# A change to a kernel

A Trainium2 kernel in raw Bass for eight cores. Each change is traced through the code before it is run; then its result is given, and at the end why.

## The inputs

From the reference program:

~~~python
D_MODEL = 2048
BATCH = 8
SEQ = 2048
DEPTH = 4
CHUNK = 64
QBLK = 128
EPS = 1e-6
A_HEADS = 8
A_NOPE = 128
A_ROPE = 64
A_VDIM = 128
A_QLORA = 512
A_KVLORA = 256
ROPE_THETA = 10000.0
B_HEADS = 8
B_HDIM = 128
B_PREV = 8
B_BAND = (B_PREV + 1) * CHUNK
REL_CLIP = 128
SG_WIDTH = D_MODEL
SG_GROUPS = 8
SG_LEN = 128
A_WIDTH = A_HEADS * A_VDIM
B_WIDTH = B_HEADS * B_HDIM
AB_WIDTH = A_WIDTH + B_WIDTH
AB_IN = A_QLORA + A_KVLORA + A_ROPE + 3 * B_WIDTH + AB_WIDTH
N_EVEN = (DEPTH + 1) // 2
N_ODD = DEPTH // 2
kernel_name = "hybrid_mla_bandattn_gmlp_sandwich_adaln"
def setup_inputs(seed: int = 0) -> dict:
    key = jax.random.key(seed)
    ks = jax.random.split(key, 20)
    f32 = jnp.float32
    nrm = lambda k, shp, s: jax.random.normal(k, shp, f32) * s
    return {
        "x": nrm(ks[0], (BATCH, SEQ, D_MODEL), 1.0),
        "c": nrm(ks[1], (BATCH, D_MODEL), 1.0),
        "w_mod": nrm(ks[2], (DEPTH, D_MODEL, 3 * D_MODEL), 0.5 * D_MODEL ** -0.5),
        "b_mod": nrm(ks[3], (DEPTH, 3 * D_MODEL), 0.01),
        "g_pre": 1.0 + nrm(ks[4], (DEPTH, D_MODEL), 0.05),
        "g_post": 1.0 + nrm(ks[5], (DEPTH, D_MODEL), 0.05),
        "ab_w_in": nrm(ks[6], (N_EVEN, D_MODEL, AB_IN), D_MODEL ** -0.5),
        "a_g_q": 1.0 + nrm(ks[7], (N_EVEN, A_QLORA), 0.05),
        "a_w_uq": nrm(ks[8], (N_EVEN, A_QLORA, A_HEADS * (A_NOPE + A_ROPE)), A_QLORA ** -0.5),
        "a_g_kv": 1.0 + nrm(ks[9], (N_EVEN, A_KVLORA), 0.05),
        "a_w_ukv": nrm(ks[10], (N_EVEN, A_KVLORA, A_HEADS * (A_NOPE + A_VDIM)), A_KVLORA ** -0.5),
        "b_rel_bias": nrm(ks[11], (N_EVEN, B_HEADS, 2 * REL_CLIP + 1), 0.5),
        "ab_w_out": nrm(ks[12], (N_EVEN, AB_WIDTH, D_MODEL), AB_WIDTH ** -0.5),
        "sg_w_in": nrm(ks[13], (N_ODD, D_MODEL, 3 * SG_WIDTH), D_MODEL ** -0.5),
        "sg_ln_g": 1.0 + nrm(ks[14], (N_ODD, SG_WIDTH), 0.05),
        "sg_ln_b": nrm(ks[15], (N_ODD, SG_WIDTH), 0.01),
        "sg_w_s": nrm(ks[16], (N_ODD, SG_GROUPS, SG_LEN, SG_LEN), 0.5 * SG_LEN ** -0.5),
        "sg_b_s": 1.0 + nrm(ks[17], (N_ODD, SG_GROUPS, SG_LEN), 0.05),
        "sg_w_out": nrm(ks[18], (N_ODD, SG_WIDTH, D_MODEL), SG_WIDTH ** -0.5),
    }
~~~

## The kernel

This version passes the check below. Parts that the changes do not touch are left out, as marked.

~~~python
import numpy as np
from contextlib import ExitStack
import concourse.bass as bass
import concourse.mybir as mybir
from concourse.bass_utils import run_bass_kernel_spmd
F32 = mybir.dt.float32
BF16 = mybir.dt.bfloat16
AF = mybir.ActivationFunctionType
ALU = mybir.AluOpType
AX = mybir.AxisListType
S = 2048
D = 2048
# ... lines 13 to 15 left out
class Sema:
# ... lines 17 to 22 left out
    def up(self, key, by=1):
        self.n += by
        self.values[key] = self.n
        return by
    def also(self, key):
        self.values[key] = self.n
    def at(self, key):
        return self.values.get(key, 0) if self.first else self.values[key]
# ... lines 31 to 33 left out
        self.seen = {}
    def wait_ge(self, sema, key, less=0):
        v = sema.at(key) - less
        if v > self.seen.get(sema.name, 0):
            self.seen[sema.name] = v
            self.e.wait_ge(sema.h, v)
class Banks:
# ... lines 41 to 44 left out
        self.sema = sema
        self.held = {}
    def put(self, b, key):
        old = self.held.get(b)
        self.held[b] = key
        self.of[key] = b
        if old is None or self.first:
            return self.sema["mm"], "start"
        return self.sema[self.out[old]], ("out", old)
    def at(self, key):
        return self.of.get(key, 0) if self.first else self.of[key]
    def taken(self, key, sema):
        self.out[key] = sema.name
        sema.also(("out", key))
class Slabs:
    def __init__(self):
        self.held = {}
    def put(self, buf, key):
        old = self.held.get(buf)
        self.held[buf] = key
        return "start" if old is None else ("done", old)
# ... lines 66 to 82 left out
SLAB = slab_plan()
MODS = {-1: [(0, 1), (0, 0)], 0: [(0, 2), (1, 1), (1, 0)], 1: [(1, 2), (2, 1), (2, 0)], 2: [(2, 2), (3, 1), (3, 0)], 3: [(3, 2)]}
MOD_STEPS = 18
IN_SLABS = (("bq0", "bq", 0, 832), ("bq1", "bq", 4, 1344), ("bk0", "bk", 0, 1856), ("bk1", "bk", 4, 2368),
# ... lines 87 to 93 stand in the diff
    j, k = divmod(s - 1, 11)
    return range(MOD_STEPS * j + 2 * k, MOD_STEPS * j + 2 * k + 2) if 0 <= j < len(MODS[stage]) and k < 9 else range(0)
MOD_FROM = 2
MOD_EVERY = 19
def odd_step(stage, k):
    j, s = divmod(k - MOD_FROM, MOD_EVERY)
    return MOD_STEPS * j + s if k >= MOD_FROM and j < len(MODS[stage]) and s < 16 else None
# ... lines 101 to 114 left out
def attn_items():
    items = []
    for p in range(8):
        for g in range(4):
            tiles = []
            if p < 4:
                for kt in range(4 * g + 4):
                    c0 = 0 if kt < 4 * g else (kt - 4 * g) * 128
                    tiles.append((p, g, kt, c0, 512 - c0, 8 if kt >= 4 * g else -1))
            else:
                for u in range(8):
                    if 4 * g - 4 + u >= 0:
                        c0 = 0 if u < 4 else 128 * (u - 4)
# ... lines 128 to 131 left out
ITEMS = attn_items()
PAIR_AT = [[it[0] for it in ITEMS].index(p) for p in range(8)]
LA = 3
TURN = 3
def score_banks():
    at = []
    side = 1
    for p, g, kt, c0, N, u, last, final in ITEMS:
# ... lines 140 to 167 left out
def program(tables):
    nc = bass.Bass("TRN2", target_bir_lowering=False)
    def din(name, shape, dt=F32):
        return nc.dram_tensor(name, list(shape), dt, kind="ExternalInput").ap()
    def dscr(name, shape, dt):
        return nc.dram_tensor(name, list(shape), dt).ap()
# ... lines 174 to 182 left out
    a_w_uq = din("a_w_uq", [2, 512, 1536])
# ... lines 184 to 187 left out
    crep = din("crep", [128, 16])
    ab_w_out = din("ab_w_out", [2, D, D])
    sg_w_in = din("sg_w_in", [2, D, 6144])
    lng_col = din("lng_col", [128, 32])
    lnb_col = din("lnb_col", [128, 32])
    sg_w_s = din("sg_w_s", [2, 8, 128, 128])
# ... lines 194 to 200 stand in the diff
    XB = dscr("XB", [S, D], F32)
# ... lines 202 to 208 stand in the diff
    BK = dscr("BK", [8, 128, S], BF16)
# ... lines 210 to 216 stand in the diff
            return es.enter_context(nc.sbuf_tensor(name, list(shape), dt))
        A = sb("A", [128, 16 * 2048], BF16)
        A3 = A[:].rearrange("p (k t) -> p k t", t=2048)
        AR = sb("AR", [128, 142 * 512], BF16)
        WB = [AR[:, 8192 * i:8192 * (i + 1)] for i in range(4)]
        V2 = AR[:, 32768:40960]
# ... lines 223 to 243 left out
        def H(i):
            return SL[i // 2][:, (i % 2) * 2048:(i % 2) * 2048 + 2048]
        def H32(i):
            return H(i).bitcast(F32)
        def Fs(j):
            return SL[j].bitcast(F32)
        def bank(b):
            return PS[:, b * 512:(b + 1) * 512]
        def mc(kind):
            return mcol[:, 16 * kind:16 * kind + 16]
        mrows = AR[0:32, 72400:72656].bitcast(F32)
        ident32 = AR[0:32, 72336:72400].bitcast(F32)
        def wview(key, nkc, ncols):
# ... lines 257 to 263 stand in the diff
            return AR[:, 69632 + 256 * (t % 2):69632 + 256 * (t % 2) + 256].bitcast(F32)
        rot = AR[:, 70144:70400].bitcast(F32)
        def vst(s):
            return AR[:, 65536 + 516 * s:65536 + 516 * s + 516].rearrange("p (h c) -> p h c", c=129)
# ... lines 268 to 275 left out
        def pair(p, what, n=4096):
# ... lines 277 to 280 left out
        def hqr(p):
            return pair(p, "qr").rearrange("p (h t) -> p h t", t=2048)
# ... lines 283 to 317 left out
        def sema(name):
            semas[name] = Sema(es, nc, name, tables)
            return semas[name]
        mm = sema("mm")
        mm.values["start"] = 0
        act_done = sema("act_done")
        dve_done = sema("dve_done")
        pool_done = sema("pool_done")
        ld_const = sema("ld_const")
        ld_ident = sema("ld_ident")
        ld_col = sema("ld_col")
        ld_w = [sema("ld_w%d" % i) for i in range(4)]
        ld_mod = [sema("ld_mod%d" % i) for i in range(7)]
        ld_blk = [sema("ld_blk%d" % i) for i in range(3)]
        ld_cst = [sema("ld_cst%d" % i) for i in range(2)]
        st_v = [sema("st_v%d" % i) for i in range(7)]
        ld_v = {2: sema("ld_v2"), 3: sema("ld_v3")}
        st_row = sema("st_row")
# ... lines 336 to 342 stand in the diff
        ld_bs = sema("ld_bs")
        st_ug = [sema("st_ug%d" % i) for i in range(3)]
        ld_ug = [sema("ld_ug%d" % i) for i in range(2)]
        banks = Banks(tables, semas)
        def w_sema(key):
            return ld_w[SLAB[key]]
        def block_in(stage, i):
            return ld_blk[i % 3] if stage % 2 == 1 and stage > 0 else ld_mod[i % mring(stage)]
        def eslot(key):
            name, l, i = key
            return i % 7 if name in ("va", "bv") else FM_AT.get((name, i), i % 4)
        def xbuf(n, t):
            return Fs(6) if n < 0 and t % 3 == 2 else Fs(3 + t % 3)
        def yrow(t):
            return Fs((1, 2, 6)[t % 3])
        def hring(n):
            return 4 if n < 0 else 3
# ... lines 360 to 366 stand in the diff
            def b6():
                turn["b6"] += 1
                return (turn["b6"] - 1) % 6
# ... lines 370 to 375 left out
            def nfm():
                turn["fm"] += 1
                return 4 * ((turn["fm"] - 1) % 2)
            def transposes(n, t):
                pe.wait_ge(dve_done, ("h", n, t))
                for q in range(2):
                    pe.wait_ge(*banks.put(6 + q, ("tr", n, t, q)))
                    tp = bank(6 + q).bitcast(BF16)
                    for j in range(8):
                        fc = 8 * q + j
                        ins = e.transpose(tp[:, j * 128:(j + 1) * 128], hrow(n, t)[:, fc * 128:(fc + 1) * 128], identb[:])
                    ins.then_inc(mm.h, mm.up(("tr", n, t, q)))
# ... lines 388 to 390 left out
            def out_stage(l):
                for u, (t, cg) in enumerate(OUT_UNITS):
# ... lines 393 to 402 left out
                    for kc in range(16):
                        ins = e.matmul(bank(b), A3[:, kc, t * 128:(t + 1) * 128], wv[:, kc, :], start=kc == 0, stop=kc == 15)
# ... lines 405 to 416 left out
            def fm_block(key, nkc, lhs, rhs):
                b0 = nfm()
                for tg in range(4):
                    pe.wait_ge(*banks.put(b0 + tg, key + (tg,)))
                for kc in range(nkc):
                    for tg in range(4):
                        ins = e.matmul(bank(b0 + tg), lhs(kc), rhs(kc, tg), start=kc == 0, stop=kc == nkc - 1)
                        if kc == nkc - 1:
                            ins.then_inc(mm.h, mm.up(key + (tg,)))
            def tokens_A(kc, tg):
                return A3[:, kc, tg * 512:(tg + 1) * 512]
            def start_sum(j):
# ... lines 429 to 431 left out
                for c in range(16):
                    ins = e.matmul(bank(j)[:, c:c + 1], macc(-1)[:, c * 128:(c + 1) * 128], onesf[:, 0:1], start=True, stop=True)
# ... lines 434 to 444 left out
            def lowrank_units(l, units):
                for t, name in units:
# ... lines 447 to 457 left out
                    for kc in range(16):
                        ins = e.matmul(bank(b)[:, 0:n], A3[:, kc, t * 128:(t + 1) * 128], wv[:, kc, :], start=kc == 0, stop=kc == 15)
# ... lines 460 to 463 left out
            def lowrank_turn(l, t):
# ... lines 465 to 468 left out
                pe.wait_ge(*banks.put(b, key))
                tp = bank(b).bitcast(BF16)
                for j in range(7):
                    ins = e.transpose(tp[:, j * 128:(j + 1) * 128], tq(t)[:, j * 128:(j + 1) * 128], identb[:])
                ins.then_inc(mm.h, mm.up(key))
# ... lines 474 to 490 left out
            def even_projection(l):
                lowrank(l)
                w = ("ukv", l)
                wkv = wview(w, 2, 2048)
                wkv4 = wkv.rearrange("p k (h c) -> p k h c", c=256)
# ... lines 496 to 502 stand in the diff
                                 lambda kc, tg: cn[:, 4 + kc, tg * 512:(tg + 1) * 512])
                    elif name == "va":
                        b0 = nfm()
                        for i in range(4 * h, 4 * h + 4):
                            t, half = i // 2, i % 2
                            b = b0 + i % 4
                            key = ("va", l, i)
                            pe.wait_ge(*banks.put(b, key))
                            for kc in range(2):
                                ins = e.matmul(bank(b), cn[:, 4 + kc, t * 128:(t + 1) * 128], wkv4[:, kc, 4 * half:4 * half + 4, 128:256],
                                               start=kc == 0, stop=kc == 1)
# ... lines 514 to 525 stand in the diff
                    w = (name, l)
                    wv = wview(w, 16, 512)
                    pe.wait_ge(w_sema(w), w)
                    if even_final(l, s) is not None:
                        mod_sum(l, even_final(l, s))
                    if fam in ("bq", "bk"):
                        cb = s % 4
                        fm_block((fam, l, blk0 + cb), 16, lambda kc: wv[:, kc, cb * 128:(cb + 1) * 128], tokens_A)
                    else:
                        for t in range(4 * (s % 4), 4 * (s % 4) + 4):
                            b = nb()
                            key = (fam, l, 16 * blk0 + t)
                            pe.wait_ge(*banks.put(b, key))
                            for kc in range(16):
                                ins = e.matmul(bank(b), A3[:, kc, t * 128:(t + 1) * 128], wv[:, kc, :], start=kc == 0, stop=kc == 15)
                            ins.then_inc(mm.h, mm.up(key))
                    if s % 4 == 3:
                        mm.also(("done", w))
            def attention(l):
                opened = {}
                for step in range(STEPS):
                    if step < len(ITEMS):
                        p, g, kt, c0, N, u, last, final = ITEMS[step]
                        q0 = g * 512 + c0
                        for k in range(SCORE_AT[step][1]):
                            pe.wait_ge(*banks.put(SCORE_AT[step][0] + k, ("s", l, step, k)))
                        ld = ld_pair[p % 2]
                        pe.wait_ge(ld["q"], (l, p))
                        pe.wait_ge(ld["k"], (l, p))
                        for h in range(2):
                            ins = e.matmul(sbank(step)[:, h, 0:N], hk(p)[:, h, kt * 128:(kt + 1) * 128], hq(p)[:, h, q0:q0 + N],
# ... lines 557 to 562 stand in the diff
                        ins.then_inc(mm.h, mm.up(("s", l, step)))
                    if LA <= step < len(ITEMS) + LA:
                        it = step - LA
                        p, g, kt, c0, N, u, last, final = ITEMS[it]
                        if u == 8 or 0 <= u < 4:
                            pe.wait_ge(pool_done, ("mask", l, it))
                        else:
                            pe.wait_ge(act_done, ("p", l, it))
                        pe.wait_ge(ld_pair[p % 2]["v"], (l, p))
                        for qt in range(c0 // 128, (c0 + N) // 128):
                            for h in range(2):
# ... lines 574 to 576 left out
                                if fresh:
                                    pe.wait_ge(*banks.put(ob, ("ob", l, p, g, ob)))
                                    opened[ob] = (p, g)
                                c = qt * 128 - c0
                                ins = e.matmul(regions(ob)[:, r % 3, :], pt(it)[:, h, c:c + 128], hv(p)[:, kt, h, :],
                                               start=fresh, stop=kt == 4 * g + qt, skip_group_check=True)
                        ins.then_inc(mm.h, mm.up(("pv", l, it)))
# ... lines 584 to 587 left out
                    if turned_at(step) is not None:
                        p, g = turned_at(step)
                        pe.wait_ge(pool_done, ("yg", l, p, g, 2))
                        pe.wait_ge(*banks.put(3, ("ytr", l, p, g)))
                        tp = bank(3).bitcast(BF16)
                        for h in range(2):
                            for qt in range(4):
                                ins = e.transpose(tp[:, (4 * h + qt) * 128:(4 * h + qt + 1) * 128], ytok(g)[:, qt, h, :], identb[:])
                        ins.then_inc(mm.h, mm.up(("ytr", l, p, g)))
            def odd_projection(l):
                tick = 0
                k = 0
                for fc in range(16):
                    cg, cb = fc // 4, fc % 4
                    for kind, tg in fc_units(fc):
# ... lines 603 to 610 left out
                        for kc in range(16):
                            ins = e.matmul(bank(b), wv[:, kc, cb * 128:(cb + 1) * 128], A3[:, kc, tg * 512:(tg + 1) * 512],
# ... lines 613 to 626 left out
            def spatial_turn(l):
                pe.wait_ge(dve_done, ("wsmask", l))
                for half in range(2):
# ... lines 630 to 632 left out
                    for j in range(4):
                        ins = e.matmul(bank(b)[:, j * 128:(j + 1) * 128], wsb[:, half * 4 + j, :], identb[:], start=True, stop=True)
# ... lines 635 to 881 left out
        def dve_program(e):
# ... lines 883 to 944 left out
            def take_fm(key):
                s = eslot(key)
                for tg in range(4):
                    if on_dve(key, tg):
                        k = key + (tg,)
                        dve.wait_ge(mm, k)
                        dve.wait_ge(st_e[s], key, less=16)
# ... lines 952 to 954 left out
            def mod_step(stage, i):
# ... lines 956 to 960 left out
                if k < 16:
                    if k == 0:
                        dve.wait_ge(act_done, "csF")
                        if j > 0 and stage < 0:
                            dve.wait_ge(mm, ("mcol", 0))
                        elif j > 0:
                            dve.wait_ge(st_row, MODS[stage][j - 1])
# ... lines 968 to 973 stand in the diff
                        e.scalar_tensor_tensor(acc, src, csF[:, k:k + 1], acc, ALU.mult, ALU.add
                                               ).then_inc(dve_done.h, dve_done.up(("mk", stage, j, k)))
            def start_scale():
                dve.wait_ge(mm, ("mcol", 0))
                e.tensor_tensor(mc(1), bank(0)[:, 0:16], first_t[:, 0:16], ALU.add).then_inc(dve_done.h, dve_done.up("scale"))
                banks.taken(("mcol", 0), dve_done)
# ... lines 980 to 982 left out
            def start_shift():
                dve.wait_ge(mm, ("mcol", 1))
                e.tensor_tensor(mc(0), bank(1)[:, 0:16], first_t[:, 16:32], ALU.add).then_inc(dve_done.h, dve_done.up("col0"))
                banks.taken(("mcol", 1), dve_done)
            def mod_finish(stage, j):
# ... lines 988 to 991 left out
                for c in range(4):
                    key = ("mod", l, kind, c)
                    dve.wait_ge(mm, ("mod", l, kind, 3))
                    e.tensor_tensor(acc[:, c * 512:(c + 1) * 512], bank(banks.at(key))[0:1, :], mblock(stage, i)[0:1, c * 512:(c + 1) * 512],
                                    ALU.add).then_inc(dve_done.h, dve_done.up(("mk", stage, j, 16)))
# ... lines 997 to 1005 left out
                else:
                    e.tensor_tensor(acc, acc, mblock(stage, i + 1)[0:1, :], ALU.mult).then_inc(dve_done.h, dve_done.up(("mk", stage, j, 17)))
                dve_done.also(("row", l, kind))
            def lowrank(l, t):
# ... lines 1010 to 1016 left out
                e.tensor_tensor(rot, kv[:, 256:384], cst(t), ALU.mult).then_inc(dve_done.h, dve_done.up(("erot", l, t)))
                dve.wait_ge(dve_done, ("erec", l, t))
                e.tensor_scalar(tq(t)[:, 512:768], kv[:, 0:256], est[:, c + 5:c + 6], None, ALU.mult
# ... lines 1020 to 1027 stand in the diff
                key = ("etr", l, t)
                tp = bank(banks.at(key)).bitcast(BF16)
                dve.wait_ge(mm, key)
                if l > 0:
                    dve.wait_ge(dve_done, ("h", l - 1, 15))
                for k0, n, g_t, g0 in ((0, 4, gq_t, i * 4), (4, 2, gkv_t, i * 2)):
                    e.tensor_tensor(cn[:, k0:k0 + n, t * 128:(t + 1) * 128],
                                    tp[:, k0 * 128:(k0 + n) * 128].rearrange("p (k t) -> p k t", t=128),
                                    g_t[:, g0:g0 + n].unsqueeze(2).broadcast_to([128, n, 128]), ALU.mult
# ... lines 1037 to 1052 stand in the diff
                    dve.wait_ge(mm, key)
                    dve.wait_ge(st_v[s], key, less=16)
                    e.tensor_copy(vst(s)[:, :, 0:128], bank(banks.at(key)).rearrange("p (h c) -> p h c", c=128)
                                  ).then_inc(dve_done.h, dve_done.up(("e", key)))
                    banks.taken(key, dve_done)
            def turned_key(l):
                wv1 = wview(("kv", l), 16, 384)
                dve.wait_ge(w_sema(("kv", l)), ("kv", l))
# ... lines 1061 to 1063 left out
            def even_projection(l):
# ... lines 1065 to 1084 left out
                lowrank_take(l, 15)
                ones = AR[:, 65536:65536 + 3612].rearrange("p (h c) -> p h c", c=129)[:, :, 128:129]
                dve.wait_ge(mm, ("tr", l - 1, 14, 1))
# ... lines 1088 to 1098 stand in the diff
                    elif name == "va":
# ... lines 1100 to 1106 stand in the diff
                        mod_finish(l, even_final(l, s))
                    if fam in ("bq", "bk"):
                        take_fm((fam, l, blk0 + s % 4))
                    elif fam == "bv":
                        for t in range(4 * (s % 4), 4 * (s % 4) + 4):
                            take_values(("bv", l, 16 * blk0 + t))
                    for i in even_slot(l, s):
                        mod_step(l, i)
            def attention(l):
                for step in range(STEPS):
# ... lines 1117 to 1123 left out
                    if step < len(ITEMS):
                        p, g, kt, c0, N, u, last, final = ITEMS[step]
                        if 3 <= u < 8:
                            nb_, b0 = (min(256, N), 0) if u >= 4 else (128, 256)
                            dve.wait_ge(mm, ("s", l, step))
                            dve.wait_ge(dve_done, ("bt", l, p))
                            e.tensor_tensor(sbank(step)[:, :, 0:nb_], sbank(step)[:, :, 0:nb_], bt(p)[:, :, b0:b0 + nb_], ALU.add
                                            ).then_inc(dve_done.h, dve_done.up(("bias", l, step)))
# ... lines 1132 to 1273 left out
        def pool_program(e):
            pool = Engine(e)
            slabs = Slabs()
            def slab(key):
                kind, l = key[0], key[1]
                i = l // 2
                b = SLAB[key]
                pool.wait_ge(mm, slabs.put(b, key))
                def load(src, nkc, ncols, width=None):
                    view = WB[b][:, 0:nkc * (width or ncols)].rearrange("p (k c) -> p k c", c=width or ncols)
                    e.dma_start(out=view[:, :, 0:ncols], in_=src.rearrange("(k p) c -> p k c", p=128)
                                ).then_inc(ld_w[b].h, ld_w[b].up(key, 16))
                if kind == "q":
                    load(ab_w_in[i][:, 0:512], 16, 512)
                elif kind == "kv":
                    load(ab_w_in[i][:, 512:832], 16, 320, 384)
# ... lines 1290 to 1298 stand in the diff
                    load((ab_w_out if l % 2 == 0 else sg_w_out)[i][:, cg * 512:(cg + 1) * 512], 16, 512)
                elif kind in ("u", "g", "v"):
                    c0 = {"u": 0, "v": 2048, "g": 4096}[kind] + key[2] * 512
                    load(sg_w_in[i][:, c0:c0 + 512], 16, 512)
                else:
                    c0 = [col for name, fam, blk0, col in IN_SLABS if name == kind][0]
                    load(ab_w_in[i][:, c0:c0 + 512], 16, 512)
# ... lines 1306 to 1316 left out
            def mod_block(stage, i):
# ... lines 1318 to 1327 left out
                elif k == 16:
                    e.dma_start(out=mblock(stage, i)[0:1, :], in_=b_mod[l:l + 1, kind * 2048:(kind + 1) * 2048]
                                ).then_inc(sem_.h, sem_.up((stage, i), 16))
                else:
# ... lines 1332 to 1342 stand in the diff
                slab((IN_SLABS[3][0], l))
                for s in range(-1, 40):
                    for i in even_slot(l, s + 1):
                        if i >= 3:
# ... lines 1347 to 1356 stand in the diff
                            pool.wait_ge(pool_done, prev)
                            prev = None
                        if u == 8:
                            pool.wait_ge(act_done, ("p", l, step))
                            e.memset(pt(step)[64:128, :, 0:64], 0.0).then_inc(pool_done.h, pool_done.up(("mask", l, step)))
                            mask = ("mask", l, step)
                        elif 0 <= u < 4:
                            pool.wait_ge(act_done, ("p", l, step))
                            e.memset(pt(step)[0:64, :, N - 64:N], 0.0).then_inc(pool_done.h, pool_done.up(("mask", l, step)))
                            mask = ("mask", l, step)
                        if p == 7 and g == 0 and last:
                            pool.wait_ge(mm, ("pair", l, 5))
                            slab(("out", l, 1))
                            slab(("out", l, 2))
                    if step >= LA and closes(ITEMS[step - LA]) is not None:
                        p, g = ITEMS[step - LA][0:2]
                        ob = closes(ITEMS[step - LA])
                        r0, r1 = 3 * ob, min(3 * ob + 3, 8)
                        prev = ("yg", l, p, g, ob)
                        pool.wait_ge(pool_done, mask)
                        if p == 0 and g == 0:
                            pool.wait_ge(st_e[1], ("gt", l, 61))
                            pool.wait_ge(st_e[2], ("gt", l, 62))
# ... lines 1380 to 1433 left out
        def sp_program(e):
# ... lines 1435 to 1465 left out
            def load_x(n, t):
                if n >= 1:
                    sp.wait_ge(st_x[t % 3], (n - 1, t))
# ... lines 1469 to 1471 left out
            def load_cst(l, t):
                if t >= 2:
                    sp.wait_ge(dve_done, ("erot", l, t - 2))
                e.dma_start(out=cst(t), in_=ropect[t * 128:(t + 1) * 128, :]).then_inc(ld_cst[t % 2].h, ld_cst[t % 2].up((l, t), 16))
# ... lines 1476 to 1485 stand in the diff
                sp.wait_ge(done, ("e", key))
                c = AR[:, 65536 + 516 * s:65536 + 516 * s + 516]
                e.dma_start(out=dst[t * 128:(t + 1) * 128, half * 516:(half + 1) * 516], in_=c).then_inc(st_v[s].h, st_v[s].up(key, 16))
            def even_projection(l):
                if l > 0:
                    for t in range(16):
                        load_cst(l, t)
                    sp.wait_ge(st_x[1], (l - 1, 13))
                    sp.wait_ge(act_done, ("x2", l - 1, 13))
# ... lines 1495 to 1505 stand in the diff
                    name, fam, blk0, c0 = IN_SLABS[s // 4]
                    if even_final(l, s) is not None:
                        mod_row(*MODS[l][even_final(l, s)])
                    if fam in ("bq", "bk"):
                        store_fm((fam, l, blk0 + s % 4))
                    for t in range(4 * (s % 4), 4 * (s % 4) + 4):
                        if fam == "bv":
                            store_values(("bv", l, 16 * blk0 + t), BV, t, blk0)
                        elif fam == "gt":
# ... lines 1515 to 1517 left out
                            e.dma_start(out=GT[t * 128:(t + 1) * 128, blk0 * 512:(blk0 + 1) * 512], in_=H(12 + k)[:, 0:512]
                                        ).then_inc(st_e[k].h, st_e[k].up(key, 16))
# ... lines 1520 to 1522 left out
            def stored(key):
                sem_ = st_v if key[0] in ("va", "bv") else st_e
                sp.wait_ge(sem_[eslot(key)], key)
            def pair_loads(l, p):
                ld = ld_pair[p % 2]
                h = 2 * p if p < 4 else 2 * p - 8
                names = ("qn", "kn", "va") if p < 4 else ("bq", "bk", "bv")
                src_q, src_k, src_v = (QN, KN, VA) if p < 4 else (BQ, BK, BV)
                if p >= 2:
                    sp.wait_ge(mm, ("pair", l, p - 2))
                    sp.wait_ge(pool_done, ("yg", l, p - 2, 3, 2))
# ... lines 1534 to 1540 stand in the diff
                    sp.wait_ge(mm, ("done", ("gt3", l)))
                if p >= 4:
                    e.dma_start(out=bt(p)[:, :, 0:256], in_=tb4[l // 2, h:h + 2].rearrange("h p c -> p h c")
                                ).then_inc(ld["b"].h, ld["b"].up((l, p), 16))
                    e.dma_start(out=bt(p)[:, :, 256:384], in_=tb3[l // 2, h:h + 2].rearrange("h p c -> p h c")
                                ).then_inc(ld["b"].h, ld["b"].up((l, p), 16))
                for i in range(2):
                    stored((names[0], l, h + i))
                    stored((names[1], l, h + i))
                e.dma_start(out=hq(p), in_=src_q[h:h + 2].rearrange("h p t -> p h t")).then_inc(ld["q"].h, ld["q"].up((l, p), 16))
                e.dma_start(out=hk(p), in_=src_k[h:h + 2].rearrange("h p t -> p h t")).then_inc(ld["k"].h, ld["k"].up((l, p), 16))
                for i in range(25, 32):
                    stored((names[2], l, i))
# ... lines 1554 to 1567 stand in the diff
                            ).then_inc(ld["g"].h, ld["g"].up((l, p), 16))
            def attention(l):
                for p in range(2, 8):
                    pair_loads(l, p)
            def out_stage(l):
                if l + 1 < DEPTH:
                    columns(l + 1)
                if l % 2 == 0:
                    sp.wait_ge(mm, ("pair", l, 6))
                    sp.wait_ge(pool_done, ("yg", l, 6, 3, 2))
# ... lines 1578 to 1582 left out
                else:
# ... lines 1584 to 1587 left out
                    sp.wait_ge(pool_done, ("sp", l, 15, 3))
# ... lines 1589 to 1679 left out
def _host_inputs(inputs, b):
# ... lines 1681 to 1684 left out
        return np.ascontiguousarray(np.asarray(v, dtype=f).reshape(-1, 128).T)
    def cols(m):
        return np.ascontiguousarray(np.concatenate([col(m[l]) for l in range(m.shape[0])], axis=1))
# ... lines 1688 to 1695 left out
    tb3 = np.empty((2, 8, 128, 128), dtype=f)
    tb3[:, :, 0:64, :] = TB[:, :, :, 128:256]
    tb3[:, :, 64:128, :] = TB[:, :, :, 64:192]
    crep = np.ascontiguousarray(np.broadcast_to(tab[:, :, 256].reshape(1, 16), (128, 16)), dtype=f)
    half = 32
# ... lines 1701 to 1706 stand in the diff
        "x": x, "ccol": col(c), "first_col": first,
        "w_mod": inputs["w_mod"], "b_mod": inputs["b_mod"],
        "g_pre": inputs["g_pre"], "g_post": inputs["g_post"],
        "ab_w_in": inputs["ab_w_in"], "gq_col": cols(np.asarray(inputs["a_g_q"])), "a_w_uq": inputs["a_w_uq"],
        "gkv_col": cols(np.asarray(inputs["a_g_kv"])), "a_w_ukv": inputs["a_w_ukv"],
# ... lines 1712 to 1718 stand in the diff
def kernel(**inputs):
    inputs = {k: np.asarray(v) for k, v in inputs.items()}
    if DEPTH not in _NC:
# ... lines 1722 to 1735 left out
~~~

## The check

Each version is built for the chip and then run in the instruction-level simulator with its race detector on. The run must end, and the outputs must be finite and agree with the reference within bounds. A version can fail by a data race, a semaphore race, a deadlock, NaN or inf, wrong values, a read of memory that it has not written, or a refusal by the build. The simulator fills memory that was never written with NaN and refuses most reads of bytes that still belong to an earlier tile.

## Change 1, to the kernel above

~~~diff
--- before.py
+++ after.py
@@ -87,7 +87,9 @@
             ("bv0", "bv", 0, 2880), ("bv1", "bv", 1, 3392),
             ("gt0", "gt", 0, 3904), ("gt1", "gt", 1, 4416), ("gt2", "gt", 2, 4928), ("gt3", "gt", 3, 5440))
 HEAD_ORDER = [(name, h) for h in range(8) for name in ("kn", "va", "qn", "qr")]
-FM_AT = {it: k % 4 for k, it in enumerate([it for it in HEAD_ORDER if it[0] != "va"])}
+FM_AT = {it: k % 4 for k, it in enumerate([it for it in HEAD_ORDER if it[0] in ("kn", "qn")])}
+def rotary_units(h):
+    return ((2 * h + i, (2 * h + i) // 4, (2 * h + i) % 4) for i in range(2))
 def mod_steps(stage):
     return 16 if stage < 0 else MOD_STEPS
 def even_slot(stage, s):
@@ -194,7 +196,7 @@
     sg_b_s = din("sg_b_s", [2, 1024])
     sg_w_out = din("sg_w_out", [2, D, D])
     ident_d = din("ident", [128, 128])
-    ropecs = din("ropecs", [128, S])
+    ropecs = din("ropecs", [4, 128, 1024])
     ropect = din("ropect", [S, 128])
     out = nc.dram_tensor("out", [S, D], F32, kind="ExternalOutput").ap()
     XA = dscr("XA", [S, D], F32)
@@ -202,7 +204,7 @@
     X = {-1: x_in, 0: XB, 1: XA, 2: XB, 3: out}
     MROW = dscr("MROW", [12, D], F32)
     QN = dscr("QN", [8, 128, S], BF16)
-    QR = dscr("QR", [8, 128, S], BF16)
+    QR = dscr("QR", [4, 128, S], BF16)
     KN = dscr("KN", [8, 128, S], BF16)
     VA = dscr("VA", [S, 8 * 129], BF16)
     BQ = dscr("BQ", [8, 128, S], BF16)
@@ -210,7 +212,7 @@
     BV = dscr("BV", [S, 8 * 129], BF16)
     GT = dscr("GT", [S, D], BF16)
     UG = dscr("UG", [16, 128, S], BF16)
-    FM_DST = {"kn": KN, "qn": QN, "qr": QR, "bq": BQ, "bk": BK}
+    FM_DST = {"kn": KN, "qn": QN, "bq": BQ, "bk": BK}
     es = ExitStack()
     with es:
         def sb(name, shape, dt):
@@ -257,7 +259,15 @@
             return WB[SLAB[key]][:, 0:nkc * ncols].rearrange("p (k c) -> p k c", c=ncols)
         cn = AR[:, 32768:32768 + 6 * 2048].rearrange("p (k t) -> p k t", t=2048)
         KR = AR[:, 53280:55328]
-        CS = Fs(4)
+        def cs(tg):
+            return AR[:, 49152 + 2048 * (tg % 2):51200 + 2048 * (tg % 2)].bitcast(F32).rearrange("p (k t) -> p k t", t=512)
+        def turned(n):
+            return AR[:, 45056 + 2048 * (n % 2):47104 + 2048 * (n % 2)].bitcast(F32).rearrange("p (k t) -> p k t", t=512)
+        def qslot(n):
+            return AR[:, 55328 + 512 * (n % 3):55840 + 512 * (n % 3)]
+        def uq_views(l):
+            w = WB[SLAB[("uq", l)]]
+            return w[:, 0:6144], w[:, 6144:8192]
         def tq(t):
             return AR[:, 55328 + 896 * (t % 2):55328 + 896 * (t % 2) + 896]
         def cst(t):
@@ -336,7 +346,8 @@
         ld_rep = sema("ld_rep")
         ld_x = [sema("ld_x%d" % i) for i in range(3)]
         st_x = [sema("st_x%d" % i) for i in range(3)]
-        ld_cs = sema("ld_cs")
+        ld_cs = [sema("ld_cs%d" % i) for i in range(2)]
+        st_q = [sema("st_q%d" % i) for i in range(3)]
         st_e = [sema("st_e%d" % i) for i in range(4)]
         ld_pair = [{n: sema("ld_%s%d" % (n, p)) for n in ("q", "qr", "k", "v", "g", "b")} for p in range(2)]
         ld_ws = sema("ld_ws")
@@ -360,7 +371,7 @@
         def hrow(n, t):
             return (HB[0], HB[1], H(14), H(15))[t % 4] if n < 0 else (HB[0], HB[1], H(15))[t % 3]
         def on_dve(key, part):
-            return part % 2 == 0
+            return part % 2 == 0 and key[0] != "va"
         def pe_program(e):
             pe = Engine(e)
             turn = {"b6": 0, "nb": 0, "fm": 0, "lr": 0}
@@ -496,7 +507,8 @@
                 pe.wait_ge(w_sema(w), w)
                 pe.wait_ge(dve_done, ("ecn", l, 15))
                 wuq = ("uq", l)
-                wq4 = WB[SLAB[wuq]].rearrange("p (k h c) -> p k h c", k=4, c=256)
+                wq4 = uq_views(l)[0].rearrange("p (k h c) -> p k h c", k=4, c=192)
+                wr4 = uq_views(l)[1].rearrange("p (k j c) -> p k j c", k=4, c=128)
                 for name, h in HEAD_ORDER:
                     if name == "kn":
                         fm_block(("kn", l, h), 2, lambda kc: wkv[:, kc, h * 256:h * 256 + 128],
@@ -514,12 +526,20 @@
                             ins.then_inc(mm.h, mm.up(key))
                         if h == 7:
                             mm.also(("done", w))
+                    elif name == "qn":
+                        pe.wait_ge(w_sema(wuq), wuq)
+                        fm_block((name, l, h), 4, lambda kc: wq4[:, kc, h, 0:128],
+                                 lambda kc, tg: cn[:, kc, tg * 512:(tg + 1) * 512])
                     else:
-                        c0 = 0 if name == "qn" else 128
-                        pe.wait_ge(w_sema(wuq), wuq)
                         pe.wait_ge(dve_done, ("uqrot", l))
-                        fm_block((name, l, h), 4, lambda kc: wq4[:, kc, h, c0:c0 + 128],
-                                 lambda kc, tg: cn[:, kc, tg * 512:(tg + 1) * 512])
+                        b0 = nfm()
+                        for n, tg, j in rotary_units(h):
+                            key = ("qr", l, n)
+                            b = b0 + n % 2
+                            pe.wait_ge(*banks.put(b, key))
+                            for kc in range(4):
+                                ins = e.matmul(bank(b), wr4[:, kc, j, :], cn[:, kc, tg * 512:(tg + 1) * 512], start=kc == 0, stop=kc == 3)
+                            ins.then_inc(mm.h, mm.up(key))
                 mm.also(("done", wuq))
                 for s in range(40):
                     name, fam, blk0, c0 = IN_SLABS[s // 4]
@@ -557,6 +577,7 @@
                                            start=True, stop=p >= 4)
                         if p < 4:
                             pe.wait_ge(ld["qr"], (l, p))
+                            pe.wait_ge(pool_done, ("qz", l, p))
                             for h in range(2):
                                 ins = e.matmul(sbank(step)[:, h, 0:N], KR[:, kt * 128:(kt + 1) * 128], hqr(p)[:, h, q0:q0 + N],
                                                start=False, stop=True)
@@ -968,6 +989,8 @@
                         elif stage > 0:
                             dve.wait_ge(st_x[0], (stage - 1, 15))
                             dve.wait_ge(act_done, ("x2", stage - 1, 15))
+                        if j == 0 and stage >= 0 and stage % 2 == 0:
+                            dve.wait_ge(pool_done, ("e", ("qr", stage, 15)))
                         e.tensor_scalar(acc, src, csF[:, 0:1], None, ALU.mult).then_inc(dve_done.h, dve_done.up(("mk", stage, j, 0)))
                     else:
                         dve.wait_ge(dve_done, ("mk", stage, j, k - 1))
@@ -1020,8 +1043,9 @@
                                 ).then_inc(dve_done.h, dve_done.up(("ekvn", l, t)))
                 banks.taken(("ekv", l, t), dve_done)
                 dve.wait_ge(dve_done, ("erot", l, t))
-                half = [rot[:, 64 * k:64 * k + 64].unsqueeze(1).broadcast_to([128, 2, 64]) for k in range(2)]
-                e.tensor_tensor(tq(t)[:, 768:896].rearrange("p (r c) -> p r c", c=64), half[0], half[1], ALU.add
+                half = [rot[:, 64 * k:64 * k + 64].rearrange("p (x c) -> p x c", c=32).unsqueeze(2).broadcast_to([128, 2, 2, 32])
+                        for k in range(2)]
+                e.tensor_tensor(tq(t)[:, 768:896].rearrange("p (x r c) -> p x r c", x=2, r=2), half[0], half[1], ALU.add
                                 ).then_inc(dve_done.h, dve_done.up(("tqk", l, t)))
             def lowrank_take(l, t):
                 i = l // 2
@@ -1037,16 +1061,22 @@
                                     ).then_inc(dve_done.h, dve_done.up(("ecn", l, t)))
                 e.tensor_copy(KR[:, t * 128:(t + 1) * 128], tp[:, 768:896]).then_inc(dve_done.h, dve_done.up(("kr", l, t)))
                 banks.taken(key, dve_done)
-            def take_rotary(key):
-                s = eslot(key)
-                for tg in range(4):
-                    k = key + (tg,)
-                    dve.wait_ge(mm, k)
-                    dve.wait_ge(ld_cs, key[1])
-                    dve.wait_ge(st_e[s], key, less=16)
-                    e.tensor_tensor(H(12 + s)[:, tg * 512:(tg + 1) * 512], bank(banks.at(k)), CS[:, tg * 512:(tg + 1) * 512], ALU.mult
-                                    ).then_inc(dve_done.h, dve_done.up(("e", k)))
-                    banks.taken(k, dve_done)
+            def take_rotary(l, n, tg):
+                key = ("qr", l, n)
+                raw = bank(banks.at(key))
+                cos, sin = cs(tg)[:, 0, :], cs(tg)[:, 1, :]
+                t = turned(n)
+                dve.wait_ge(mm, key)
+                dve.wait_ge(ld_cs[tg % 2], (l, tg))
+                if n >= 2:
+                    dve.wait_ge(pool_done, ("e", ("qr", l, n - 2)))
+                elif l > 0:
+                    dve.wait_ge(st_x[0], (l - 1, 15))
+                    dve.wait_ge(act_done, ("x2", l - 1, 15))
+                e.tensor_tensor(t[:, 0, :], raw, cos, ALU.mult).then_inc(dve_done.h, dve_done.up(("qt", l, n)))
+                e.tensor_tensor(t[0:64, 1, :], raw[64:128, :], sin[64:128, :], ALU.mult).then_inc(dve_done.h, dve_done.up(("qt", l, n)))
+                e.tensor_tensor(t[64:128, 1, :], raw[0:64, :], sin[0:64, :], ALU.mult).then_inc(dve_done.h, dve_done.up(("qt", l, n)))
+                banks.taken(key, dve_done)
             def take_values(key):
                 if on_dve(key, key[2]):
                     s = eslot(key)
@@ -1088,11 +1118,12 @@
                 dve.wait_ge(mm, ("tr", l - 1, 15, 1))
                 e.memset(ones, 1.0).then_inc(dve_done.h, dve_done.up(("vones", l)))
                 dve.wait_ge(dve_done, ("vones", l))
-                wq4 = WB[SLAB[("uq", l)]].rearrange("p (k h c) -> p k h c", k=4, c=256)
+                wq = uq_views(l)[0].rearrange("p (kj hh c) -> p kj hh c", hh=2, c=192)
+                wr = uq_views(l)[1].rearrange("p (kj x hh c) -> p kj x hh c", x=2, hh=2, c=32)
                 dve.wait_ge(w_sema(("uq", l)), ("uq", l))
-                e.tensor_scalar(wq4[:, :, :, 192:224], wq4[:, :, :, 160:192], -1.0, None, ALU.mult
-                                ).then_inc(dve_done.h, dve_done.up(("uqrot", l)))
-                e.tensor_copy(wq4[:, :, :, 224:256], wq4[:, :, :, 128:160]).then_inc(dve_done.h, dve_done.up(("uqrot", l)))
+                for x in range(2):
+                    e.tensor_copy(wr[:, :, x, :, :], wq[:, :, :, 128 + 32 * x:160 + 32 * x]
+                                  ).then_inc(dve_done.h, dve_done.up(("uqrot", l)))
                 for name, h in HEAD_ORDER:
                     if name == "kn":
                         take_fm(("kn", l, h))
@@ -1100,7 +1131,8 @@
                         for i in range(4 * h, 4 * h + 4):
                             take_values(("va", l, i))
                     elif name == "qr":
-                        take_rotary(("qr", l, h))
+                        for n, tg, j in rotary_units(h):
+                            take_rotary(l, n, tg)
                 for s in range(40):
                     name, fam, blk0, c0 = IN_SLABS[s // 4]
                     if even_final(l, s) is not None:
@@ -1290,9 +1322,9 @@
                 elif kind == "ukv":
                     load(a_w_ukv[i], 2, 2048)
                 elif kind == "uq":
-                    wq4 = WB[b].rearrange("p (k h c) -> p k h c", k=4, c=256)
+                    wq4 = uq_views(l)[0].rearrange("p (k h c) -> p k h c", k=4, c=192)
                     for kc in range(4):
-                        e.dma_start(out=wq4[:, kc, :, 0:192], in_=a_w_uq[i, kc * 128:(kc + 1) * 128, :].rearrange("p (h c) -> p h c", c=192)
+                        e.dma_start(out=wq4[:, kc, :, :], in_=a_w_uq[i, kc * 128:(kc + 1) * 128, :].rearrange("p (h c) -> p h c", c=192)
                                     ).then_inc(ld_w[b].h, ld_w[b].up(key, 16))
                 elif kind == "out":
                     cg = key[2]
@@ -1332,11 +1364,23 @@
                     e.dma_start(out=mblock(stage, i)[0:1, :], in_=(g_post if kind == 2 else g_pre)[l:l + 1, :]
                                 ).then_inc(sem_.h, sem_.up((stage, i), 16))
             def even_projection(l):
-                pool.wait_ge(mm, ("va", l, 7))
-                slab((IN_SLABS[0][0], l))
-                pool.wait_ge(mm, ("va", l, 19))
-                slab((IN_SLABS[1][0], l))
-                slab((IN_SLABS[2][0], l))
+                for h in range(8):
+                    if h == 1:
+                        pool.wait_ge(mm, ("va", l, 7))
+                        slab((IN_SLABS[0][0], l))
+                    if h == 4:
+                        pool.wait_ge(mm, ("va", l, 19))
+                        slab((IN_SLABS[1][0], l))
+                    if h == 7:
+                        slab((IN_SLABS[2][0], l))
+                    for n, tg, j in rotary_units(h):
+                        pool.wait_ge(dve_done, ("qt", l, n))
+                        if n >= 3:
+                            pool.wait_ge(st_q[n % 3], (l, n - 3))
+                        else:
+                            pool.wait_ge(mm, ("etr", l, 15))
+                        e.tensor_tensor(qslot(n), turned(n)[:, 0, :], turned(n)[:, 1, :], ALU.add
+                                        ).then_inc(pool_done.h, pool_done.up(("e", ("qr", l, n))))
                 pool.wait_ge(mm, ("done", ("uq", l)))
                 for i in range(3):
                     mod_block(l, i)
@@ -1347,10 +1391,30 @@
                             mod_block(l, i)
                     if s % 4 == 2 and s // 4 + 4 < 10:
                         slab((IN_SLABS[s // 4 + 4][0], l))
+                pool.wait_ge(st_row, MODS[l][-1])
+                clear_rotary(l, 0)
+            def clear_rotary(l, p):
+                pool_done.also(("beforeqz", l, p))
+                pool.wait_ge(pool_done, ("beforeqz", l, p))
+                for x in range(2):
+                    for hh in range(2):
+                        r0 = 64 * x + 32 * (1 - hh)
+                        e.memset(hqr(p)[r0:r0 + 32, hh, :], 0.0).then_inc(pool_done.h, pool_done.up(("qz", l, p)))
+                pool.wait_ge(pool_done, ("qz", l, p))
             def attention(l):
                 slab(("out", l, 0))
                 prev = None
                 for step in range(len(ITEMS) + LA):
+                    for p in range(1, 4):
+                        if step == PAIR_AT[p - 1] + 28:
+                            if p == 1:
+                                for k in range(4):
+                                    pool.wait_ge(st_e[k], ("gt", l, 60 + k))
+                                for i in range(25, 32):
+                                    pool.wait_ge(st_v[eslot(("bv", l, i))], ("bv", l, i))
+                            else:
+                                pool.wait_ge(mm, ("pair", l, p - 2))
+                            clear_rotary(l, p)
                     if step < len(ITEMS):
                         p, g, kt, c0, N, u, last, final = ITEMS[step]
                         if (u == 8 or 0 <= u < 4) and prev is not None:
@@ -1476,10 +1540,17 @@
             def store_fm(key):
                 s = eslot(key)
                 if key[0] != "qn":
-                    sp.wait_ge(dve_done, ("e", key + (3 if key[0] == "qr" else 2,)))
-                if key[0] != "qr":
-                    sp.wait_ge(act_done, ("e", key + (3,)))
+                    sp.wait_ge(dve_done, ("e", key + (2,)))
+                sp.wait_ge(act_done, ("e", key + (3,)))
                 e.dma_start(out=FM_DST[key[0]][key[2]], in_=H(12 + s)).then_inc(st_e[s].h, st_e[s].up(key, 16))
+            def load_cs(l, tg):
+                if tg >= 2:
+                    sp.wait_ge(dve_done, ("qt", l, 4 * tg - 5))
+                e.dma_start(out=cs(tg).rearrange("p k t -> p (k t)"), in_=ropecs[tg]
+                            ).then_inc(ld_cs[tg % 2].h, ld_cs[tg % 2].up((l, tg), 16))
+            def store_rotary(l, n, tg, j):
+                sp.wait_ge(pool_done, ("e", ("qr", l, n)))
+                e.dma_start(out=QR[j, :, tg * 512:(tg + 1) * 512], in_=qslot(n)).then_inc(st_q[n % 3].h, st_q[n % 3].up((l, n), 16))
             def store_values(key, dst, t, half):
                 s = eslot(key)
                 done = dve_done if on_dve(key, key[2]) else act_done
@@ -1495,11 +1566,17 @@
                     sp.wait_ge(dve_done, ("h", l - 1, 13))
                 else:
                     sp.wait_ge(dve_done, ("h", -1, 13))
-                e.dma_start(out=CS, in_=ropecs[:, :]).then_inc(ld_cs.h, ld_cs.up(l, 16))
+                load_cs(l, 0)
+                load_cs(l, 1)
                 for name, h in HEAD_ORDER:
                     if name == "va":
                         for i in range(4 * h, 4 * h + 4):
                             store_values(("va", l, i), VA, i // 2, i % 2)
+                    elif name == "qr":
+                        for n, tg, j in rotary_units(h):
+                            store_rotary(l, n, tg, j)
+                            if n in (3, 7):
+                                load_cs(l, tg + 2)
                     else:
                         store_fm((name, l, h))
                 for s in range(40):
@@ -1534,7 +1611,9 @@
                 elif p == 0:
                     sp.wait_ge(st_row, MODS[l][-1])
                     sp.wait_ge(mm, ("done", ("uq", l)))
-                    sp.wait_ge(dve_done, ("e", ("qr", l, 7, 3)))
+                    sp.wait_ge(pool_done, ("e", ("qr", l, 15)))
+                    for n in (13, 14, 15):
+                        sp.wait_ge(st_q[n % 3], (l, n))
                 else:
                     sp.wait_ge(mm, ("done", ("gt2", l)))
                 if p == 7:
@@ -1554,14 +1633,15 @@
                 e.dma_start(out=hv(p).rearrange("p t h c -> p t (h c)"), in_=src_v[:, h * 129:h * 129 + 258].rearrange("(t p) c -> p t c", p=128)
                             ).then_inc(ld["v"].h, ld["v"].up((l, p), 16))
                 if p < 4:
-                    for i in range(2):
-                        stored(("qr", l, h + i))
                     if p == 1:
                         for i in range(60, 64):
                             stored(("gt", l, i))
                         for i in range(25, 32):
                             stored(("bv", l, i))
-                    e.dma_start(out=hqr(p), in_=QR[h:h + 2].rearrange("h p t -> p h t")).then_inc(ld["qr"].h, ld["qr"].up((l, p), 16))
+                    for x in range(2):
+                        for hh in range(2):
+                            r0 = 64 * x + 32 * hh
+                            e.dma_start(out=hqr(p)[r0:r0 + 32, hh, :], in_=QR[p, r0:r0 + 32, :]).then_inc(ld["qr"].h, ld["qr"].up((l, p), 16))
                 for i in range(4):
                     stored(("gt", l, 16 * (p // 2) + 12 + i))
                 e.dma_start(out=hg(p).rearrange("p t h c -> p t (h c)"), in_=GT[:, p * 256:(p + 1) * 256].rearrange("(t p) c -> p t c", p=128)
@@ -1701,6 +1781,8 @@
     freqs = (10000.0 ** (-np.arange(half, dtype=f) / f(half))).astype(f)
     ang = (np.arange(S, dtype=f)[None, :] * freqs[:, None]).astype(f)
     cs = np.concatenate([np.cos(ang), np.cos(ang), np.sin(ang), np.sin(ang)], 0).astype(f)
+    rows = (np.concatenate([np.cos(ang)] * 4, 0), np.concatenate([np.sin(ang), np.sin(ang), -np.sin(ang), -np.sin(ang)], 0))
+    cs4 = np.stack([np.concatenate([r[:, 512 * k:512 * k + 512] for r in rows], 1) for k in range(4)], 0).astype(f)
     b0 = np.asarray(inputs["b_mod"], dtype=f)[0]
     first = np.concatenate([col(b0[2048:4096]), col(b0[0:2048]), col(np.asarray(inputs["g_pre"], dtype=f)[0])], axis=1)
     d = {
@@ -1712,7 +1794,7 @@
         "tb4": tb4, "tb3": tb3, "crep": crep, "ab_w_out": inputs["ab_w_out"],
         "sg_w_in": inputs["sg_w_in"], "lng_col": cols(np.asarray(inputs["sg_ln_g"])), "lnb_col": cols(np.asarray(inputs["sg_ln_b"])),
         "sg_w_s": inputs["sg_w_s"], "sg_b_s": np.asarray(inputs["sg_b_s"], dtype=f).reshape(2, 1024), "sg_w_out": inputs["sg_w_out"],
-        "ident": np.eye(128, dtype=f), "ropecs": cs, "ropect": cs.T,
+        "ident": np.eye(128, dtype=f), "ropecs": cs4, "ropect": cs.T,
     }
     return {k: np.ascontiguousarray(np.asarray(v, dtype=f)) for k, v in d.items()}
 _NC = {}
~~~

### Trace

1. The hunks in order.
- `FM_AT` keeps only kn and qn; `rotary_units(h)` yields (n, tg, j).
- `ropecs` becomes [4,128,1024], `QR` becomes [4,128,S], and `FM_DST` loses qr.
- `CS` goes; `cs`, `turned`, `qslot` and `uq_views` arrive as AR ranges.
- Semaphores: `ld_cs` becomes two, and three `st_q` are new.
- `on_dve` is false for va.
- PE: uq is split into 192-wide heads plus packed rotary columns, with one bank per rotary unit; a `qz` wait is added in attention.
- DVE: a wait in `mod_step`, the `tqk` order, `take_rotary`, the weight repack.
- Pool: the uq load, the final rotary add, `clear_rotary`.
- SP: `load_cs`, `store_rotary`, split QR loads, new waits. Host: `cs4`.

2. Does the algebra hold? The repack views are `(kj hh c)` with c=192 and `(kj x hh c)` with c=32, so row 64x+32hh+c of a unit is half x, head hh. The copies have shape [128,16,2,32] on both sides. `turned[0:64,1]` takes `raw[64:128]` times sin rows 64..127, which the host fills with -sin, so x=0 gives q1·cos - q2·sin. Rows 64..127 give q2·cos + q1·sin. `tqk` writes (x r c) with r broadcast, so KR row 64x+32r+c is rotated key half x for either r. The dot product matches, provided that the other head's rows are zero.

3. Are the indices complete? Units h=0: n=0,1, tg=0, j=0,1. h=3: n=6,7, tg=1, j=2,3. h=7: n=14,15, tg=3, j=2,3. All 16 (tg, j) blocks of QR are stored. `ropecs[tg]` is cos 512 then sin 512, as `cs(tg)` reads it.

4. Where do the new buffers lie? `cn` ends at 45056; `turned` is 45056..49152; `cs` is 49152..53248, below KR at 53280. `qslot` is 55328..56864, inside the old `tq` range, which ends at 57120. The definition of SL is left out, but the old CS was `Fs(4)`, and the kept waits on (l-1, 13), with 13%3=1, fit xbuf `Fs(4)`. `turned` waits for `st_x[0]` at (l-1, 15) and x2, the pair that `mod_step` uses for its accumulator. That fits `Fs(3)`. For l=0 no explicit wait stands; n=0 waits mm qr, which follows `ecn` 15, itself after the transposes that waited for `("h", -1, 15)`. The last block has been normalised by then.

5. Does `mod_step` overwrite `turned`? The added wait for pool `("e", ("qr", stage, 15))` at j=0, k=0 orders the accumulator after Pool's last read. Every mod step of an even layer comes after the head loop in DVE order, so it cannot block the rotary work.

6. Rings. `turned(n)`: n=2 waits for pool e 0; n=15 for 13. `qslot`: n=3 waits for st_q (l,0); n=15 for 12; n<3 waits for etr 15, the last reader of `tq`. `cs`: `load_cs(2)` comes after n=3 and waits qt 3; `load_cs(3)` comes after n=7 and waits qt 7. Those are the last users of slots 0 and 1. `qt` is recorded after the third multiply, so Pool sees all three.

7. Semaphore races? Each `ld_cs` has one load outstanding, the next following DVE's wait on the former. Within a layer, a `st_q` slot's next store follows Pool's wait for its predecessor. The four QR loads share one `ld["qr"]`, but PE waits for the full 64, the form that the Trainium skill's DMA page asks for: only the full count means that the data landed.

8. PSUM. `nfm` alternates 0, 4, so kn uses 0-3, va 4-7, qn 0-3, qr 4 and 5. `banks.taken` follows the third multiply. Banks 6, 7 left by qr keep the va key, so va's next put waits for ACT. Legality: in each multiply the PSUM input and the SBUF input start together at 0 or 64; with only one SBUF input the Vector page's quadrant hang does not apply. Pool touches SBUF only.

9. Does va on ACT lose an order? Stores of va now wait for `act_done` alone, while the ones column is DVE's. SP's kn store for h=0 first waits `dve_done` for kn part 2, later than `vones` in DVE's count, so every va store follows it. ACT's own lines are left out; `on_dve` is the shared selector in `take_values` and `store_values`.

10. Can Pool deadlock? h=1: va 7 needs banks 4,5 from units 0,1, which need no Pool result, and ACT taking va 2,3. h=4: va 19 needs DVE units 6,7, which need pool 4,5, done in h=2. h=7: bk0's slab must wait for an earlier owner. The plan is left out, but the old code put bk0 before its explicit wait on uq and bk1 after. If the owner is ukv, it is done after va of h=7, which needs units 12,13 and so pool 10,11. That closes. Were the owner uq, Pool would wait on n=15; nothing printed says so, and four buffers filled in order (q, kv, ukv, uq, bq0, bq1, bk0, bk1) give ukv.

11. Who zeroes the other head's rows? `clear_rotary` writes 64x+32(1-hh) for head hh; the loads write 64x+32hh. Disjoint, together all 128 rows. PE waits for both `ld["qr"]` and `qz`. p=0: Pool has waited for uq done and the last mod row stored, matching SP's `st_row` and uq waits. p=1 at step 28 of pair 0's 40 items: it waits for gt 60..63 and bv 25..31, those that SP has before the same tile. p=2 at step 68 waits for mm pair 0; its masks were issued long before by Pool, so no cycle.

12. DRAM order: SP waits for st_q of 13, 14, 15 at p=0, which covers all three cumulative semaphores, hence all sixteen stores, before any QR load.

13. Weight slab: the DMA fills 0:6144; DVE fills 6144:8192 after `w_sema`, itself behind the slab's release. PE's qr waits `uqrot`; `("done", uq)` is recorded after qr of h=7.

14. Weighing: no fault survived. The riskiest access is Pool's memset in `hqr(p)`, whose placement is left out; for p=0 `pool.wait_ge(st_row, MODS[l][-1])` closes it, for p=1 the gt and bv waits. The residue is in unseen lines (slab plan, ACT's va path). The forecast is a pass.

Verdict before the run: it passes the check (chance of passing: 80 in 100).

### Result

The version passed the check.

## Why change 1 passed

A near version failed with a data race:

~~~text
RaceCondition: Serialization hazard (Pool instruction with Q7 core 2 writing SBUF partitions 32-47 then Pool instruction with Q7 core 0 writing SBUF partitions 32-47): the earlier instruction is Pool instruction #150 and engine Pool is only synchronized with Pool instructions through #147 when the current instruction issues; two Q7 cores both reading, or both writing, the same 16 SBUF partitions at the same time can corrupt data and hang the Pool engine (seen on trn2 hardware). Make the Pool engine wait for the earlier instruction's completion before it issues the current one.
Earlier instruction:
[cut]
~~~

From that version to this one:

~~~diff
--- before.py
+++ after.py
@@ -1395,8 +1395,11 @@
                 clear_rotary(l, 0)
             def clear_rotary(l, p):
+                pool_done.also(("beforeqz", l, p))
+                pool.wait_ge(pool_done, ("beforeqz", l, p))
                 for x in range(2):
                     for hh in range(2):
                         r0 = 64 * x + 32 * (1 - hh)
                         e.memset(hqr(p)[r0:r0 + 32, hh, :], 0.0).then_inc(pool_done.h, pool_done.up(("qz", l, p)))
+                pool.wait_ge(pool_done, ("qz", l, p))
             def attention(l):
                 slab(("out", l, 0))
~~~

The riskiest place is Pool's own queue around the `clear_rotary` memsets. The message gives the deciding rule: two Q7 cores must not write the same 16 partitions at once. Cores are counted from each operand's start partition. The Trainium skill's GPSIMD page adds that consecutive Pool instructions are no barrier between cores.

`r0` runs 32, 0, 96, 64. In the memset at 32, core 0 writes partitions 32-47. In a Pool write that starts at 0 and reaches them, core 2 does. That is exactly the message's pair. The four memsets cover separate partitions, so they need no waits among themselves.

The near version lacks both waits. Its Pool was synchronized through #147 while #150 was the earlier write. This version's `pool_done.also(("beforeqz", l, p))` records the current count, and the wait on it holds the first memset until every earlier counted Pool instruction is complete.

The message, as cut here, does not name the pair's lines. The earlier one is likely an attention `yg` write before p=1: the Pool waits printed there cover the mask and stores, not the latest `yg`.

The closing wait on `("qz", l, p)` protects later Pool writes. A mask memset at 64 puts core 2 on 96-111, where the memset at 96 has core 0. Dropping only that wait: not run.

On a chip. No chip run of this version is shown, and a pass in the simulator leaves that open.

The trace in hindsight. Steps 2, 6 and 11 carried most of the forecast: the row algebra, the rings, and the zeroed rows being disjoint from the loaded ones and complete.

The deciding hazard was missed. Step 8 closes Pool with "Pool touches SBUF only", and steps 11 and 14 order the memsets against other engines' uses of the tile. No step counts Q7 cores from the operand's start or quotes the `beforeqz` wait and the closing `qz` wait. Step 14's `st_row` line concerns the tile's reuse, not this overlap.

Steps 4 and 10 rested on the unseen SL and slab plan, and step 9 on unseen ACT lines; the result settles those doubts for the simulator.

To carry over. When a change adds Pool compute on operands that start at a partition other than 0, count the Q7 cores from each operand's start, and check that Pool waits for its own earlier write before it and for this one before the next that overlaps with a different core.
